# A change to a kernel

A Trainium2 kernel in raw Bass. Each change is traced through the code before it is run; then its result is given, and at the end why.

## The inputs

From the reference program:

~~~python
D_MODEL = 1024
BATCH = 1
SEQ = 256
DEPTH = 2
N_MIXERS = 4
N_META = 16
Q_BLOCK = 128
EPS = 1e-6
POOL_WINDOWS = (2, 4, 8, 16)
N_POOL_GROUPS = len(POOL_WINDOWS)
POOL_GROUP = D_MODEL // N_POOL_GROUPS
N_HEADS = 16
HEAD_DIM = D_MODEL // N_HEADS
MLA_HEADS = 16
MLA_Q_RANK = 384
MLA_KV_RANK = 256
MLA_NOPE = 64
MLA_ROPE = 32
MLA_V = 64
ROPE_THETA = 10000.0
D_FF = ((-(-8 * D_MODEL // 3) + 255) // 256) * 256
DEPTH_2 = 1
GRID_W = 64
CTX_LEN = 256
HEAD_DIM_2 = 64
NA_HEADS = 8
NA_WIDTH = NA_HEADS * HEAD_DIM_2
NA_WIN_H = 8
NA_WIN_W = 16
HY_WIDTH = D_MODEL // 2
HY_ORDER = 2
HY_SHORT = 3
HY_EMB = 33
HY_BANDS = (HY_EMB - 1) // 2
HY_FFN = 64
HY_FAST_DECAY = 0.3
HY_SLOW_DECAY = 1.5
HY_TARGET = 1e-2
HY_FILTER_SCALE = 0.008
HY_PROJ = (HY_ORDER + 1) * HY_WIDTH
FFN_HIDDEN = -(-(8 * D_MODEL) // (3 * 256)) * 256
N_MOD = 6
RMS_EPS = 1e-6
NEG_INF = -1e30
IN_WIDTH = 3 * NA_WIDTH + HY_PROJ + 2 * D_MODEL
_drawn_inputs = setup_inputs
def setup_inputs(seed=0):
    out = dict(first_inputs(seed))
    for name, value in second_inputs(seed + 1).items():
        if name != "x":
            out[name + "_2"] = value
    return out
def setup_inputs(seed=0):
    import zlib
    import numpy as np
    out = dict(_drawn_inputs(seed))
    spreads = {}
    factors = {'norm_mix': 2.685,
     'norm_ffn': 3.273,
     'pool_scale': 3.194,
     'final_norm': 2.719,
     'norm1_g_2': 8.0,
     'norm2_g_2': 31.6,
     'na_rpb_2': 64.0,
     'hy_conv_b_2': 8.0,
     'hy_sin_freq_2': 8.0,
     'final_g_2': 7.871}
    for name, (base, spread) in spreads.items():
        noise = np.random.default_rng([zlib.crc32(name.encode()), seed]).standard_normal(out[name].shape)
        drawn = base * np.exp(spread * noise) if base else spread * noise
        out[name] = __import__('jax').numpy.asarray(drawn.astype(out[name].dtype))
    for name, factor in factors.items():
        out[name] = (out[name] * factor).astype(out[name].dtype)
    return out
~~~

## The kernel

This version passes the check below. Parts that the changes do not touch are left out, as marked.

~~~python
import math
import numpy as np
import concourse.bass as bass
from concourse import mybir
from contextlib import ExitStack
P = 128
D = 1024
KD = D // P
TX = 256
META = 16
TM = TX + META
FF = 2816
KF = FF // P
HEADS = 16
HD = 64
NA_HEADS = 8
NAW = 512
KN = NAW // P
HYW = 512
EPS = 1e-6
# ... lines 21 to 27 stand in the diff
STAGES = [
    ("pool", 2, 8), ("gu0", KF, 16), ("dn0", 16, 11), ("qkv", 12, 16),
    ("o1", 4, 16), ("gu1", KF, 16), ("dn1", 16, 11), ("k2", 2, 16), ("v2", 2, 16), ("q2", 2, 16),
    ("hy", 6, 16), ("gates", 8, 16), ("mix", 4, 16), ("out", 4, 16), ("gu2", KF, 16), ("dn2", 16, 11),
]
NCHUNK = {s: n for s, n, _ in STAGES}
NBLOCK = {s: k for s, _, k in STAGES} | {"q1": 16, "k1": 16, "v1": 16}
FLOW = [s for s, _, _ in STAGES]
ORDER = [n for s in FLOW for n in (("q1", "k1", "v1") if s == "qkv" else (s,))]
PAIR0 = {s: sum(n for _, n, _ in STAGES[:i]) // 2 for i, (s, _, _) in enumerate(STAGES)}
QKV_PAIRS = NCHUNK["qkv"] // 2
WAITED_FOR = ("out",)
HALVES = {16: (8, 8), 11: (6, 5), 8: (4, 4)}
# ... lines 41 to 47 left out
ADA_ORDER = ([(2, k) for k in range(8)] + [(3, k) for k in range(8)] + [(4, k) for k in range(6)]
             + [(0, k) for k in range(8)] + [(1, k) for k in range(8)]
             + [(4, k) for k in range(6, 8)] + [(5, k) for k in range(8)])
# ... lines 51 to 57 stand in the diff
HY_TILES = 2 * NCHUNK["hy"]
MIXER_TILES = HY_TILES + 2 * NCHUNK["gates"]
NA_UNITS = NA_HEADS
# ... lines 61 to 70 left out
def build(nc, A, out):
# ... lines 72 to 79 left out
    with ctx:
        def sb(name, shape, dt=fp32, scope=ctx):
            return scope.enter_context(nc.sbuf_tensor(name, shape, dt))
        def sem(name):
            return ctx.enter_context(nc.semaphore(name))
        def sems(name, n):
            return [sem(f"{name}{i}") for i in range(n)]
# ... lines 87 to 90 left out
        xh = sb("xh", [P, KD, 2 * TM], fp32r)
        xl = sb("xl", [P, KD, 2 * TM], fp32r)
        kre = sb("kre", [P, 2, 2, HYW])
        kim = sb("kim", [P, 2, 2, HYW])
        cosf = sb("cosf", [P, 2, TX])
        sinf = sb("sinf", [P, 2, TX])
        cosi = sb("cosi", [P, 2, TX])
        sini = sb("sini", [P, 2, TX])
        par = sb("par", [P, NPAR])
        ones = sb("ones", [P, P])
        ident = sb("ident", [P, P])
        norm = sb("norm", [P, 4, TM])
        rstd, stat = norm[:, 0, :], norm[:, 1, :]
        sq, ssq = norm[:, 2, :], norm[:, 3, :]
# ... lines 105 to 109 left out
        def col(name, k=0, n=1):
            return par[:, PAR[name][0] + k:PAR[name][0] + k + n]
        def dcol(name, k):
            return par[:, ds(PAR[name][0] + k, 1)]
        def gain_col(name, k):
# ... lines 115 to 142 stand in the diff
            s12 = ExitStack()
            with s12:
                adaw = sb("adaw", [P, 2, D], scope=s12)
# ... lines 146 to 172 left out
            with s3:
# ... lines 174 to 181 left out
                bias = sb("bias", [P, 2, 2, TX], scope=s3)
# ... lines 183 to 200 left out
        banks = ctx.enter_context(nc.psum_tensor("ps", [P, 8, BANK], fp32))
        ps = [banks[:, i, :] for i in range(8)]
# ... lines 203 to 205 left out
        landed = sems("weights_landed", 2)
        qkv_in = sems("qkv_landed", 4)
        split_hi = sem("weights_hi")
        split_lo = sem("weights_lo")
        used = sem("weights_used")
        const_in = sem("const_in")
        param_in = sem("param_in")
        ones_set = sem("ones_set")
        ident_set = sem("ident_set")
# ... lines 215 to 221 stand in the diff
        root_ready = sem("root_ready")
        res = sem("residual_ready")
        squared = sem("squared")
        summed = sem("summed")
# ... lines 226 to 228 left out
        nlo = sem("input_lo")
# ... lines 230 to 240 left out
        at = 0
# ... lines 242 to 244 left out
        for s, sm, base, by in (("pool", res, RES0["pool"], 4), ("dn0", res, RES0["dn0"], 1),
                                ("o1", res, RES0["o1"], 2), ("dn1", res, RES0["dn1"], 1),
                                ("out", res, RES0["out"], 2),
                                ("dn2", res, RES0["dn2"], 1)):
# ... lines 249 to 256 left out
        def load_chunk(s, q, b, first=False):
            i = (q - PAIR0[s]) * 2 + b
            n = NBLOCK[s] * P
            if not first:
                nc.sync.wait_ge(split_lo, 4 * q + (2 * b - 2))
            nc.sync.dma_start(stage[:, b, 0:n], A[f"w_{s}"][ds(i * P, P), :]).then_inc(landed[b], 16)
        def half(s, j):
            first, second = HALVES[NBLOCK[s]]
            return slice(0, first * P) if j == 0 else slice(first * P, (first + second) * P)
        def hi_part(s, q, b, j, first=False, turn=False):
            w = half(s, j)
            if s == "qkv":
                nc.scalar.wait_ge(qkv_in[2 * b + j], 16 * (q - PAIR0["qkv"] + 1))
            elif j == 0:
                before = QKV_PAIRS if PAIR0[s] > PAIR0["qkv"] else 0
                nc.scalar.wait_ge(landed[b], 16 * (q + (1 - before)))
            if not first:
                nc.scalar.wait_ge(used, 4 * q + (2 * b - 2 if turn else 2 * b + j - 3))
            nc.scalar.activation(wh[:, b, w], stage[:, b, w], ACT.Copy).then_inc(split_hi, 1)
        def lo_part(s, q, b, j, first=False, turn=False):
            w = half(s, j)
            nc.vector.wait_ge(split_hi, 4 * q + (2 * b + j + 1))
            nc.vector.tensor_tensor(wl[:, b, w], stage[:, b, w], wh[:, b, w].bitcast(fp32),
                                    ALU.subtract).then_inc(split_lo, 1)
        def tile_done(s, pair, b, j):
            return 4 * pair + (4 * PAIR0[s] + 2 * b + j + 1)
        def through(eng, s, body, part, unroll=1):
# ... lines 284 to 317 left out
        def products(psum, b, blocks, rhs, close=True, first=True, k_wait=None):
            last = None
            for n, (blk, k) in enumerate(zip(blocks, rhs)):
                if k_wait:
                    nc.tensor.wait_ge(k_wait[0], k_wait[1] + n)
                w = slice(blk * P, (blk + 1) * P)
                xhi, xlo = k
                nc.tensor.matmul(psum, wh[:, b, w], xhi, start=first and n == 0, stop=False)
                nc.tensor.matmul(psum, wl[:, b, w], xhi, start=False, stop=False)
                last = nc.tensor.matmul(psum, wh[:, b, w], xlo, start=False,
                                        stop=close and n == len(blocks) - 1)
            return last
        def wide(lo, n, k0=0, k1=KD):
            return [(xh[:, k, lo:lo + n], xl[:, k, lo:lo + n]) for k in range(k0, k1)]
        def two_tiles(s, rhs, n, before=None, k_wait=None, after_first=None):
            def chunk(q, b, drained, kw=None):
                if drained is not None:
                    nc.tensor.wait_ge(*drained)
                for j in range(2):
                    nc.tensor.wait_ge(split_lo, 4 * q + (2 * b + j + 1))
                    products(ps[2 * b + j][:, 0:n], b, range(8 * j, 8 * j + 8), rhs,
                             k_wait=kw if j == 0 else None).then_inc(used, 1)
            q0 = PAIR0[s]
            for b in range(2):
                chunk(q0, b, (before[0], before[1][b]) if before else None, k_wait if b == 0 else None)
                if b == 0 and after_first:
                    after_first()
            pairs = NCHUNK[s] // 2
            if pairs > 1:
                with nc.tensor.Fori(1, pairs) as g:
                    for b in range(2):
                        chunk(g + q0, b, (free[s], (2 * g + (b - 1)) * grows[s] + free0[s]))
        def down(s, f, n):
            q0 = PAIR0[s]
            def pair(q, u, i, waits=(None, None)):
                if i is not None:
                    nc.tensor.wait_ge(free[s], i + free0[s])
                for b in range(2):
                    if waits[b]:
                        nc.tensor.wait_ge(act_lo, waits[b] + KF * f)
                    for j, ks in enumerate((range(0, 6), range(6, 11))):
                        nc.tensor.wait_ge(split_lo, 4 * q + (2 * b + j + 1))
                        products(ps[4 + u][:, 0:n], b, ks,
                                 [(gh[:, 11 * b + k, 0:n], gl[:, 11 * b + k, 0:n]) for k in ks],
                                 first=b == 0 and j == 0, close=b == 1 and j == 1).then_inc(used, 1)
# ... lines 363 to 367 left out
        def norm_sum(n, width):
            nc.tensor.wait_ge(summed, KD + SUM0[n])
            nc.tensor.matmul(ps[6][:, 0:width], ones[:, :], ssq[:, 0:width], start=True, stop=True)\
                .then_inc(stats, 1)
        def norm_sum_in_parts(n, bank, sums, gained, last):
            nc.tensor.wait_ge(summed_gained if gained else summed, KD - 1 + (0 if gained else SUM0[n]))
            nc.tensor.matmul(ps[bank][:, 0:TX], ones[:, :], sums, start=True, stop=False)
            nc.tensor.wait_ge(last_squared, {"dn1": 1, "dn2": 3}[n] + gained)
            nc.tensor.matmul(ps[bank][:, 0:TX], ones[:, :], last, start=False, stop=True).then_inc(stats, 1)
        block = ctx.enter_context(nc.Block())
        sel_in = sem("sel_in")
        mixer_const_in = sem("mixer_const_in")
# ... lines 380 to 401 stand in the diff
        scored = sem("scored")
        soft_ready = sem("sigmoids_ready")
# ... lines 404 to 441 left out
        merged_lo = sem("merged_lo")
        fin_ready = sem("fin_ready")
# ... lines 444 to 465 stand in the diff
                        load_chunk(s, g + PAIR0[s], b)
            def ada(n, b):
                sp.wait_ge(ada_used, n - 1)
                sp.dma_start(adaw[:, b, :], A["w_ada"][ds(n * P, P), :]).then_inc(ada_in[b], 16)
# ... lines 470 to 480 left out
            def chunks_ada(s, start=0, end=None):
                with sp.Fori(start, end or NCHUNK[s] // 2) as g:
                    for b in range(2):
                        load_chunk(s, g + PAIR0[s], b)
# ... lines 485 to 493 stand in the diff
                load_chunk("gu0", PAIR0["gu0"] + 1, b)
            for b in range(2):
                sp.dma_start(adaw[:, b, :], A["w_ada"][b * P:(b + 1) * P, :]).then_inc(ada_in[b], 16)
            chunks_ada("gu0", 2)
            dn("dn0", 22, before=(20, 21))
            def load_qkv(c):
                b = c % 2
                sp.wait_ge(split_lo, 4 * (PAIR0["qkv"] + c // 2) + 2 * b - 2)
                for j in range(2):
                    i, kind = (2 * c + j) // 3, (2 * c + j) % 3
# ... lines 504 to 570 left out
            for k in range(KD):
                sp.wait_ge(fin_ready, k + 1)
                sp.dma_start(out[:, k * TX:(k + 1) * TX], fin[:, k, :]).then_inc(fin_out, 16)
            sp.wait_ge(fin_out, 16 * KD)
        @block.gpsimd
        def _(pool):
            links = [0]
            def link(ins):
                links[0] += 1
                ins.then_inc(glink, 1)
                pool.wait_ge(glink, links[0])
            pool.memset(ones[:, :], 1.0).then_inc(ones_set, 1)
# ... lines 583 to 610 stand in the diff
                    pool.wait_ge(res, k + 1 + RES0[n])
                    hk = h[:, ds(k, 1), 0:width].rearrange("p a t -> p (a t)")
                    pool.tensor_tensor(sq[:, 0:width], hk, hk, ALU.mult).then_inc(squared, 1)
                    pool.wait_ge(squared, k + 1 + SUM0[n])
                    pool.tensor_tensor(ssq[:, 0:width], ssq[:, 0:width], sq[:, 0:width], ALU.add)\
                        .then_inc(summed, 1)
                    pool.wait_ge(summed, k + 1 + SUM0[n])
            def squares_gained(n):
                link(pool.memset(ssq[:, 0:TX], 0.0))
                link(pool.memset(ssg[:, :], 0.0))
                for k in range(KD - 1):
                    pool.wait_ge(res, k + 1 + RES0[n])
# ... lines 623 to 625 left out
                    pool.wait_ge(squared, k + 1 + SUM0[n])
                    pool.tensor_tensor(ssq[:, 0:TX], ssq[:, 0:TX], sq[:, 0:TX], ALU.add).then_inc(summed, 1)
# ... lines 628 to 634 stand in the diff
            squares("o1", TX)
            pool.wait_ge(stats, STAT["ffn1"])
            pool.wait_ge(ctx_in, 16)
            link(pool.memset(ssq[:, 0:TX], 0.0))
# ... lines 639 to 641 left out
            pool.tensor_tensor(gain1[:, 4, :], col("final1", 0, 8), col("final1", 0, 8), ALU.mult).then_inc(ctx_sq, 1)
            pool.wait_ge(ctx_sq, 1)
            pool.wait_ge(stats, STAT["ctx"])
            squares_gained("dn1")
            for i in range(2 * KN):
# ... lines 647 to 649 left out
                src = kxc[:, i, 0:TX] if i < KN else q2[:, i - KN, :]
                dst = src if i < KN else q2r[:, i - KN, :]
# ... lines 652 to 663 left out
            pool.wait_ge(stats, STAT["norm1"])
# ... lines 665 to 667 left out
            pool.wait_ge(stats, STAT["norm2"])
            squares("dn2", TX, KD - 1)
        @block.scalar
        def _(act):
            links = [0]
            def link(ins):
                links[0] += 1
                ins.then_inc(alink, 1)
                act.wait_ge(alink, links[0])
            def root(n, width, dst=rstd):
                act.wait_ge(mean_ready, ROOT[n])
                act.activation(dst[:, 0:width], stat[:, 0:width], ACT.Sqrt).then_inc(root_ready, 1)
# ... lines 680 to 723 stand in the diff
                    m = 2 * pair + b
                    ahead(0)
                    act.wait_ge(scaled, m + (KF * f + 1))
                    act.activation(gate_t[:, b, 0:width], gate_t[:, b, 0:width], ACT.Silu,
                                   **({"bias": gate_t[:, b, width:width + 1]} if shifted else {}))\
                        .then_inc(silu, 1)
                    ahead(1)
                    act.wait_ge(act_ready, m + (KF * f + 1))
                    act.activation(gh[:, ds(m, 1), 0:width], up_t[:, b:b + 1, 0:width], ACT.Copy)\
# ... lines 733 to 741 stand in the diff
                ahead(1)
                if b == 1:
                    next_hi("dn0", pair, "mix1", TM)
            through(act, "dn0", dn0_chunk, hi_part, unroll=2)
            root("attn", TM)
# ... lines 747 to 804 left out
            def modulated(n, src, c0, k, shift):
                act.wait_ge(t_ready[n], k + 1)
                act.activation(xh[:, ds(k, 1), c0:c0 + TX], src[:, ds(k, 1), :], ACT.Identity,
                               bias=shift).then_inc(nhi, 1)
# ... lines 809 to 855 left out
            def hyena_tokens(j):
                act.wait_ge(hy_turned, j + 1)
                dst = ztok[:, j, :] if j < 2 else xtok[:, j - 2, :]
# ... lines 859 to 871 left out
            last = MIXER_TILES - 1
# ... lines 873 to 915 left out
            act.wait_ge(res, KD + RES0["dn2"])
            act.activation(gate_t[:, 0, 0:TX], h[:, KD - 1, 0:TX], ACT.Square).then_inc(last_squared, 1)
            root("final2", TX)
        @block.vector
        def _(dve):
            links = [0]
            def link(ins):
                links[0] += 1
                ins.then_inc(vlink, 1)
                dve.wait_ge(vlink, links[0])
            def inverse_root(n, width, bank=6):
                dve.wait_ge(stats, STAT[n])
                dve.tensor_scalar(stat[:, 0:width], ps[bank][:, 0:width], 1.0 / D, EPS, ALU.mult, ALU.add)\
# ... lines 929 to 939 stand in the diff
                for c in TWO_PI_PARTS:
                    link(dve.scalar_tensor_tensor(out=hx[:, :], in0=hk[:, :], scalar=-c, in1=hx[:, :],
# ... lines 942 to 1009 stand in the diff
                    ins = dve.tensor_tensor(hm, psum, hm, ALU.add)
                else:
                    ins = dve.scalar_tensor_tensor(out=hm, in0=psum, scalar=scale, in1=hm,
                                                   op0=ALU.mult, op1=ALU.add)
                ins.then_inc(res, 1)
                return ins
            def next_lo(n, m, gain, width, at=0):
                dve.wait_ge(nhi, m + 1 + IN0[n])
                hm = h[:, ds(m, 1), 0:width].rearrange("p a t -> p (a t)")
                dve.scalar_tensor_tensor(out=xl[:, ds(m, 1), at:at + width].rearrange("p a t -> p (a t)"), in0=hm,
# ... lines 1020 to 1036 stand in the diff
                                               scalar=0.0, op0=ALU.mult, op1=ALU.add, accum_out=moda[:, b:b + 1])
                if ctx_col is None:
                    ins.then_inc(ada_used, 1)
# ... lines 1040 to 1060 left out
            def hidden_stage(f, width, shifted=False):
# ... lines 1062 to 1092 left out
                last = KF // 2 - 1
# ... lines 1094 to 1151 left out
            def normed(n, dst, src, gain, inverse, k):
                dve.scalar_tensor_tensor(out=flat(dst[:, ds(k, 1), :]), in0=flat(src[:, ds(k, 1), 0:TX]), scalar=gain,
                                         in1=inverse[:, 0:TX], op0=ALU.mult, op1=ALU.mult).then_inc(t_ready[n], 1)
            def normed_lo(n, src, c0, k, shift):
                dve.wait_ge(nhi, k + (1 + IN0[n]))
# ... lines 1157 to 1163 stand in the diff
            inverse_root("attn", TM, 6)
            def ahead_of(n, part):
                at = n + 4
                s = "qkv" if at < 24 else "o1"
                part(s, PAIR0["qkv"] + at // 4, at // 2 % 2, at % 2)
            link(dve.memset(v1e[:, :, :], 0.0))
            link(dve.memset(keep[:, 0:1], 0.0))
            def read_tile(n):
                i, kind = n // 3, n % 3
                p = ps[QKV_BANK(n)]
                dve.wait_ge(used, 4 * PAIR0["qkv"] + n + 1)
# ... lines 1175 to 1234 left out
                    dve.wait_ge(used, tile_done("o1", 0, b, j))
# ... lines 1236 to 1243 left out
                    dve.wait_ge(used, tile_done("o1", 1, b, j))
# ... lines 1245 to 1382 left out
            for b in range(4):
# ... lines 1384 to 1392 left out
                for m in (2 * b, 2 * b + 1):
                    dve.wait_ge(merged_hi, m + 1)
                    dve.tensor_tensor(xl[:, m, 0:TX], ms[:, m % 2, :], xh[:, m, 0:TX].bitcast(fp32),
                                      ALU.subtract).then_inc(merged_lo, 1)
# ... lines 1397 to 1407 left out
            inverse_root("final2", TX)
            for k in range(KD):
                dve.scalar_tensor_tensor(out=fin[:, k, :], in0=h[:, k, 0:TX], scalar=col("final2", k),
                                         in1=rstd[:, 0:TX], op0=ALU.mult, op1=ALU.mult).then_inc(fin_ready, 1)
# ... lines 1412 to 1465 stand in the diff
                width = TX if kind == 0 else TM
                before = [m for m in range(n) if QKV_BANK(m) == QKV_BANK(n)]
# ... lines 1468 to 1471 left out
                pe.wait_ge(split_lo, 4 * PAIR0["qkv"] + n + 1)
                products(ps[QKV_BANK(n)][:, 0:width], b, range(8 * j, 8 * j + 8), wide(0, width),
                         k_wait=(nlo, IN0["dn0"] + 1) if n == 0 else None).then_inc(used, 1)
# ... lines 1475 to 1489 left out
            def turn(p):
# ... lines 1491 to 1848 left out
~~~

## The check

Each version is built for the chip and then run in the instruction-level simulator with its race detector on. The run must end, and the outputs must be finite and agree with the reference within bounds. A version can fail by a data race, a semaphore race, a deadlock, NaN or inf, wrong values, a read of memory that it has not written, or a refusal by the build. The simulator fills memory that was never written with NaN and refuses most reads of bytes that still belong to an earlier tile.

## Change 1, to the kernel above

~~~diff
--- before.py
+++ after.py
@@ -21,7 +21,6 @@
 QSCALE = HD ** -0.5
 NEG_INF = -1e30
 BANK = 512
-TAP_BANKS = ((2, 3), (7, 5))
 ROUNDER = 1.5 * 2.0 ** 23
 TWO_PI_PARTS = (6.28125, 0.0019350051879882812, 3.0199157663e-07)
 ALT = TM
@@ -51,7 +50,7 @@
 STAT = {n: i + 1 for i, n in enumerate(("pool", "ffn0", "attn", "ffn1", "ctx", "final1", "norm1", "norm2", "final2"))}
 ROOT = {n: i + 1 for i, n in enumerate(("pool", "ffn0", "attn", "ffn1", "ctx", "norm1", "final1", "norm2", "final2"))}
 RES0 = {n: KD * i for i, n in enumerate(("pool", "dn0", "o1", "dn1", "out", "dn2"))}
-SUM0 = {"pool": 0, "dn0": 8, "o1": 16, "dn1": 24, "out": 31, "dn2": 39}
+SUM0 = {"dn0": 0, "o1": 8, "dn1": 16, "out": 23, "dn2": 31}
 IN0 = {n: KD * i for i, n in enumerate(("pool", "dn0", "o1", "ctx", "x2", "out"))}
 G1, SH2, SC2A, SH1, SC1, SC2B, G2 = 0, 8, 16, 22, 30, 38, 40
 ADA_AT = {"gu0": (0, 22), "dn0": (22, 8)}
@@ -115,28 +114,26 @@
             return gain1[:, 2, ds(k, 1)] if name == "norm2" else dcol(name, k)
         s0 = ExitStack()
         with s0:
-            a0 = sb("a0", [P, KD, TM + META], scope=s0)
+            y0 = sb("y0", [P, KD, TM + META], scope=s0)
             pa = sb("pa", [P, 2, TM + META], scope=s0)
             pb = sb("pb", [P, 2, TM + META], scope=s0)
-            pooled = sb("pooled", [P, 2, 2, TM], scope=s0)
-            icnt = sb("icnt", [P, 4, TM], scope=s0)
+            mixed = sb("mixed", [P, 2, TM], scope=s0)
+            icnt = sb("icnt", [P, 4, META], scope=s0)
             squares0 = sb("squares0", [P, KD, TM], scope=s0)
             zt = sb("zt", [33, TX], scope=s0)
             hw1 = sb("hw1", [33, HD], scope=s0)
             hw2 = sb("hw2", [HD, HD], scope=s0)
-            hw3 = sb("hw3", [HD, 4 * HYW], scope=s0)
+            hw3 = sb("hw3", [HD + 1, 4 * HYW], scope=s0)
             hpar = sb("hpar", [HD, 3], scope=s0)
+            hshift = sb("hshift", [HD, 1], scope=s0)
             hx = sb("hx", [HD, TX], scope=s0)
             hk = sb("hk", [HD, TX], scope=s0)
+            hturn = sb("hturn", [HD, TX], scope=s0)
             hid = sb("hid", [HD, 2, TX], scope=s0)
-            decay = sb("decay", [P, 2, 2, HYW], scope=s0)
-            fpart = sb("fpart", [P, 2, 2, HYW], scope=s0)
-            gsum = sb("gsum", [P, 2, 2, HYW], scope=s0)
-            gdif = sb("gdif", [P, 2, 2, HYW], scope=s0)
-            hbias = sb("hbias", [P, 2, HYW], scope=s0)
-        room = squares0[:, :, :].rearrange("p k t -> p (k t)")
-        late_a, late_b = (room[:, j * 2 * (TM + META):(j + 1) * 2 * (TM + META)].rearrange("p (j t) -> p j t", j=2)
-                          for j in range(2))
+            hzero = sb("hzero", [HD + 1, P], scope=s0)
+            wboth = sb("wboth", [HD, 2, 2 * HYW], scope=s0)
+            decay = sb("decay", [P, 2, HYW], scope=s0)
+            gboth = sb("gboth", [P, 2, 2, 2, HYW], scope=s0)
         after_start = ExitStack()
         with after_start:
             hc = sb("hc", [P, KD, TX], scope=after_start)
@@ -215,7 +212,7 @@
         vlink = sem("vector_link")
         alink = sem("scalar_link")
         glink = sem("gpsimd_link")
-        h_in = sem("h_in")
+        h_in = sems("h_in", 2)
         sq0_ready = sem("squares0_ready")
         stats = sem("stats")
         mean_ready = sem("mean_ready")
@@ -380,22 +377,23 @@
         ctx_in = sem("ctx_in")
         bias_in = sems("bias_in", 2)
         z_proj = sem("filter_hidden")
+        z_arg = sem("filter_second_arg")
         z_red = sem("filter_arg")
         z_sin = sem("filter_sin")
+        hshift_set = sem("filter_shift")
+        hzero_set = sem("filter_zero_row")
+        hzero_hid = sem("filter_zero_hidden")
+        wboth_set = sem("tap_weights_joined")
         f_out = sem("filter_taps")
         f_read = sem("filter_taps_read")
-        g_ready = sem("filter_sums")
-        k_out = sem("spectrum_re_out")
-        k_re = sem("spectrum_re")
-        k_im = sem("spectrum_im")
-        k_out_im = sem("spectrum_im_out")
+        k_out = sem("spectrum_out")
+        k_read = sem("spectrum_stored")
         filter_in = sem("filter_in")
         taps_in = sem("tap_weights_in")
-        a0_ready = sem("first_normed")
-        late_ready = sem("last_group_pooled")
-        pooled_ready = sem("pooled_ready")
-        pooled_hi = sem("pooled_hi")
-        pooled_lo = sem("pooled_lo")
+        pool_hi = sem("pool_input_hi")
+        pool_lo = sem("pool_input_lo")
+        pool_read = sem("pool_read")
+        sq1_ready = sem("squares1_ready")
         qkv_read = sem("qkv_read")
         v_turned = sem("v_turned")
         v_act = sem("v_tokens")
@@ -444,22 +442,23 @@
         fin_out = sem("fin_out")
         @block.sync
         def _(sp):
+            for j in range(2):
+                sp.dma_start(h[:, 4 * j:4 * j + 4, :],
+                             A["h0"][:, 4 * j * TM:(4 * j + 4) * TM].rearrange("p (k t) -> p k t", k=4)).then_inc(h_in[j], 16)
             for dst, src in ((zt, "zt"), (hw1, "hw1"), (hpar, "hpar"), (hw2, "hw2")):
                 sp.dma_start(dst[:, :], A[src]).then_inc(filter_in, 16)
-            sp.dma_start(h[:, :, :], A["h0"].rearrange("p (k t) -> p k t", k=KD)).then_inc(h_in, 16)
             sp.dma_start(par[:, :], A["par"]).then_inc(param_in, 16)
-            sp.dma_start(hw3[:, :], A["hw3"]).then_inc(taps_in, 16)
-            sp.dma_start(decay[:, :, :, :], A["decay"].rearrange("p (a b c) -> p a b c", a=2, b=2)).then_inc(taps_in, 16)
-            for dst, src in ((icnt[:, :, :], A["icnt"].rearrange("p (k t) -> p k t", k=4)),
+            for b in range(2):
+                load_chunk("pool", 0, b, first=True)
+            sp.dma_start(hw3[0:HD, :], A["hw3"]).then_inc(taps_in, 16)
+            sp.dma_start(hw3[HD:HD + 1, 2 * HYW:4 * HYW], A["hbias"].rearrange("(o a) b -> o (a b)", o=1)).then_inc(taps_in, 16)
+            sp.dma_start(decay[:, :, :], A["decay"][:, 0:2 * HYW].rearrange("p (b c) -> p b c", b=2)).then_inc(taps_in, 16)
+            for dst, src in ((icnt[:, :, :], A["icnt"].rearrange("p (k t) -> p k t", k=4)[:, :, TX:TM]),
                              (cosf[:, :, :], A["cosf"].rearrange("p (a b) -> p a b", a=2)),
                              (sinf[:, :, :], A["sinf"].rearrange("p (a b) -> p a b", a=2)),
-                             (hbias[:, :, :], A["hbias"].rearrange("a b -> (a b)").partition_broadcast(P)
-                              .rearrange("p (a b) -> p a b", a=2))):
+                             (cosi[:, :, :], A["cosi"].rearrange("p (a b) -> p a b", a=2)),
+                             (sini[:, :, :], A["sini"].rearrange("p (a b) -> p a b", a=2))):
                 sp.dma_start(dst, src).then_inc(const_in, 16)
-            for b in range(2):
-                load_chunk("pool", 0, b, first=True)
-            for dst, src in ((cosi, "cosi"), (sini, "sini")):
-                sp.dma_start(dst[:, :, :], A[src].rearrange("p (a b) -> p a b", a=2)).then_inc(const_in, 16)
             def chunks(s):
                 with sp.Fori(0, NCHUNK[s] // 2) as g:
                     for b in range(2):
@@ -485,9 +484,9 @@
                         ada(2 * g + (ADA_AT[s][0] + b - 2), b)
             for b in range(2):
                 load_chunk("gu0", PAIR0["gu0"], b)
-            sp.wait_ge(k_re, 4)
-            sp.wait_ge(k_im, 4)
-            sp.wait_ge(pooled_lo, 4)
+            sp.wait_ge(k_read, 8)
+            sp.wait_ge(res, KD + RES0["pool"])
+            sp.wait_ge(stats, STAT["ffn0"])
             sp.dma_start(cvec[:, :, :], A["cc"].rearrange("a b -> (a b)").partition_broadcast(P)
                          .rearrange("p (a b) -> p a b", a=2)).then_inc(cvec_in, 16)
             for b in range(2):
@@ -583,28 +582,20 @@
             link(pool.memset(ident[:, :], 0.0))
             pool.affine_select(out=ident[:, :], in_=ident[:, :], compare_op=ALU.not_equal, fill=1.0,
                                base=0, pattern=[[-1, P]], channel_multiplier=1).then_inc(ident_set, 1)
-            def tap_sums(i):
-                pool.wait_ge(f_read, 2 * (i + 1))
-                one, other = fpart[:, i % 2, 0, :], fpart[:, i % 2, 1, :]
-                pool.tensor_tensor(gsum[:, i // 2, i % 2, :], one, other, ALU.add)
-                pool.tensor_tensor(gdif[:, i // 2, i % 2, :], one, other, ALU.subtract).then_inc(g_ready, 1)
-            tap_sums(0)
-            tap_sums(1)
-            pool.wait_ge(a0_ready, 1)
-            src, width = a0[:, 6:8, :], TM + META
-            for i in range(4):
-                width -= 1 << i
-                dst = (late_a, late_b)[i % 2]
-                link(pool.tensor_tensor(dst[:, :, 0:width], src[:, :, 0:width],
-                                        src[:, :, (1 << i):(1 << i) + width], ALU.add))
-                src = dst
-                if i in (1, 3):
-                    tap_sums(2 + i // 2)
-            pool.wait_ge(const_in, 16 * 6)
-            for j in range(2):
-                link(pool.tensor_tensor(late_a[:, j, 0:TM], src[:, j, 0:TM], icnt[:, 3, :], ALU.mult))
-            pool.tensor_tensor(late_b[:, :, 0:TM], late_a[:, :, 0:TM], a0[:, 6:8, 0:TM], ALU.subtract)\
-                .then_inc(late_ready, 1)
+            pool.memset(hzero[HD:HD + 1, :], 1.0).then_inc(hzero_set, 1)
+            pool.wait_ge(filter_in, 16 * 4)
+            pool.tensor_scalar(hshift[:, :], hpar[:, 1:2], hpar[:, 2:3], None, ALU.mult).then_inc(hshift_set, 1)
+            pool.wait_ge(z_arg, 1)
+            link(pool.tensor_scalar(hk[:, :], hx[:, :], 1.0 / (2 * math.pi), ROUNDER, ALU.mult, ALU.add))
+            link(pool.tensor_scalar(hk[:, :], hk[:, :], -ROUNDER, None, ALU.add))
+            for c in TWO_PI_PARTS:
+                link(pool.tensor_scalar(hturn[:, :], hk[:, :], -c, None, ALU.mult))
+                link(pool.tensor_tensor(hx[:, :], hx[:, :], hturn[:, :], ALU.add))
+            pool.tensor_scalar(hx[:, :], hx[:, :], 3.1415925, -3.1415925, ALU.min, ALU.max).then_inc(z_red, 1)
+            pool.wait_ge(taps_in, 16 * 3)
+            for n, op in enumerate((ALU.add, ALU.subtract)):
+                pool.tensor_tensor(wboth[:, n, :], hw3[0:HD, 0:2 * HYW], hw3[0:HD, 2 * HYW:4 * HYW], op)\
+                    .then_inc(wboth_set, 1)
             def squares(n, width, count=KD):
                 link(pool.memset(ssq[:, 0:width], 0.0))
                 with pool.Fori(0, count) as k:
@@ -628,7 +619,6 @@
                     pool.wait_ge(summed, k + 1 + SUM0[n])
                     link(pool.tensor_scalar(sq[:, 0:TX], sq[:, 0:TX], gain1[:, 4, k:k + 1], None, ALU.mult))
                     pool.tensor_tensor(ssg[:, :], ssg[:, :], sq[:, 0:TX], ALU.add).then_inc(summed_gained, 1)
-            squares("pool", TM)
             pool.wait_ge(stats, STAT["ffn0"])
             squares("dn0", TM)
             pool.wait_ge(stats, STAT["attn"])
@@ -680,44 +670,55 @@
             def sine(i):
                 act.wait_ge(z_red, i + 1)
                 act.activation(hid[:, i, :], hx[:, :], ACT.Sin).then_inc(z_sin, 1)
-            def pooled_lead(g):
-                if g < 3:
-                    act.wait_ge(pooled_ready, g + 1)
-                    src = pooled[:, g % 2, :, :]
-                else:
-                    act.wait_ge(late_ready, 1)
-                    src = late_b[:, :, 0:TM]
-                act.activation(xh[:, 2 * g:2 * g + 2, ALT:ALT + TM], src, ACT.Copy).then_inc(pooled_hi, 1)
-            def spectrum_im(i):
-                act.wait_ge(k_out_im, i + 1)
-                act.activation(kim[:, i // 2, i % 2, :], ps[4 + i][:, :], ACT.Copy).then_inc(k_im, 1)
-            sine(0)
-            act.wait_ge(h_in, 16)
-            for k in range(KD):
-                act.activation(squares0[:, k, :], h[:, k, :], ACT.Square).then_inc(sq0_ready, 1)
-            sine(1)
-            root("pool", TM)
-            for b in range(2):
-                for j in range(2):
-                    hi_part("pool", 0, b, j, first=True)
-            pooled_lead(0)
-            pooled_lead(1)
-            spectrum_im(0)
-            spectrum_im(1)
-            pooled_lead(2)
-            pooled_lead(3)
-            spectrum_im(2)
-            spectrum_im(3)
             def next_hi(n, m, gain, width, at=0):
                 act.wait_ge(res, m + 1 + RES0[n])
                 act.activation(xh[:, ds(m, 1), at:at + width], h[:, ds(m, 1), 0:width], ACT.Copy,
                                scale=gain_col(gain, m)).then_inc(nhi, 1)
-            def pool_chunk(pair, b, u, ahead):
+            def pool_input_hi(k):
+                act.activation(xh[:, k, ALT:ALT + TM], h[:, k, :], ACT.Copy, scale=col("mix0", k)).then_inc(pool_hi, 1)
+            def spectrum_stored(i):
+                act.wait_ge(k_out, i + 1)
+                o, part, f = i // 4, i // 2 % 2, i % 2
+                act.activation((kre, kim)[part][:, o, f, :], ps[i][:, :], ACT.Copy).then_inc(k_read, 1)
+            def gate_input(m):
+                next_hi("pool", m, "ffn0", TM)
+                act.activation(squares0[:, m, :], h[:, m, :], ACT.Square).then_inc(sq1_ready, 1)
+            for k in range(KD):
+                if k % 4 == 0:
+                    act.wait_ge(h_in[k // 4], 16)
+                act.activation(squares0[:, k, :], h[:, k, :], ACT.Square).then_inc(sq0_ready, 1)
+            act.wait_ge(param_in, 16)
+            for k in range(4):
+                pool_input_hi(k)
+            sine(0)
+            for k in range(4, KD):
+                pool_input_hi(k)
+            act.wait_ge(hshift_set, 1)
+            act.wait_ge(z_proj, 2)
+            act.activation(hx[:, :], ps[5][0:HD, 0:TX], ACT.Identity, scale=hpar[:, 2:3], bias=hshift[:, :])\
+                .then_inc(z_arg, 1)
+            for b in range(2):
                 for j in range(2):
-                    next_hi("pool", 4 * b + 2 * j, "ffn0", TM)
-                    next_hi("pool", 4 * b + 2 * j + 1, "ffn0", TM)
-                    ahead(j)
-            through(act, "pool", pool_chunk, hi_part)
+                    hi_part("pool", 0, b, j, first=True)
+            root("pool", TM)
+            sine(1)
+            act.wait_ge(z_sin, 2)
+            act.activation(hzero[0:HD, :], hid[:, 1, TX - 1:TX].to_broadcast([HD, P]), ACT.Copy, scale=-1.0)\
+                .then_inc(hzero_hid, 1)
+            act.preload_act_table(ACT.Sqrt)
+            for b in range(2):
+                for j in range(2):
+                    hi_part("gu0", PAIR0["gu0"], b, j, turn=True)
+            for m in range(2):
+                gate_input(m)
+            for m in range(2, 4):
+                gate_input(m)
+            for i in range(4):
+                spectrum_stored(i)
+            for m in range(4, KD):
+                gate_input(m)
+            for i in range(4, 8):
+                spectrum_stored(i)
             def hidden_stage(f, width, shifted=False):
                 s = f"gu{f}"
                 def chunk(pair, b, u, ahead):
@@ -733,9 +734,9 @@
                         .then_inc(act_hi, 1)
                 act.preload_act_table(ACT.Silu)
                 through(act, s, chunk, hi_part)
+            root("ffn0", TM)
             act.wait_ge(cvec_in, 16)
             act.activation(cvec[:, :, :], cvec[:, :, :], ACT.Silu).then_inc(cvec_ready, 1)
-            root("ffn0", TM)
             hidden_stage(0, TM)
             def dn0_chunk(pair, b, u, ahead):
                 ahead(0)
@@ -929,11 +930,9 @@
                     .then_inc(mean_ready, 1)
                 dve.wait_ge(root_ready, ROOT[n])
                 link(dve.reciprocal(rstd[:, 0:width], rstd[:, 0:width]))
-            def sine_argument(i):
-                dve.wait_ge(z_proj, i + 1)
-                if i:
-                    dve.wait_ge(z_sin, i)
-                link(dve.tensor_scalar(hx[:, :], ps[i][0:HD, 0:TX], hpar[:, i:i + 1], hpar[:, 2:3],
+            def first_sine_argument():
+                dve.wait_ge(z_proj, 1)
+                link(dve.tensor_scalar(hx[:, :], ps[4][0:HD, 0:TX], hpar[:, 0:1], hpar[:, 2:3],
                                        ALU.add, ALU.mult))
                 link(dve.tensor_scalar(hk[:, :], hx[:, :], 1.0 / (2 * math.pi), ROUNDER, ALU.mult, ALU.add))
                 link(dve.tensor_scalar(hk[:, :], hk[:, :], -ROUNDER, None, ALU.add))
@@ -942,68 +941,35 @@
                                                   op0=ALU.mult, op1=ALU.add))
                 dve.tensor_scalar(hx[:, :], hx[:, :], 3.1415925, -3.1415925, ALU.min, ALU.max).then_inc(z_red, 1)
             def taps(i):
-                for d in range(2):
-                    dve.wait_ge(f_out, 2 * i + d + 1)
-                    if i >= 2 and d == 0:
-                        dve.wait_ge(g_ready, i - 1)
-                    dve.tensor_tensor(fpart[:, i % 2, d, :], ps[TAP_BANKS[i % 2][d]][:, :], decay[:, d, i % 2, :],
-                                      ALU.mult).then_inc(f_read, 1)
-            def spectrum_re(i):
-                dve.wait_ge(k_out, i + 1)
-                dve.tensor_tensor(kre[:, i // 2, i % 2, :], ps[i][:, :], hbias[:, i // 2, :], ALU.add)\
-                    .then_inc(k_re, 1)
-            def window_means(g):
-                src, width = a0[:, 2 * g:2 * g + 2, :], TM + META
+                dve.wait_ge(f_out, i + 1)
+                dve.tensor_tensor(gboth[:, i // 4, i % 2, i // 2 % 2, :], ps[i][:, :], decay[:, i // 2 % 2, :],
+                                  ALU.mult).then_inc(f_read, 1)
+            def pool_input_lo(k):
+                dve.wait_ge(pool_hi, k + 1)
+                dve.scalar_tensor_tensor(out=xl[:, k, ALT:ALT + TM], in0=h[:, k, :], scalar=col("mix0", k),
+                                         in1=xh[:, k, ALT:ALT + TM].bitcast(fp32), op0=ALU.mult, op1=ALU.subtract)\
+                    .then_inc(pool_lo, 1)
+            def pool_scaled(m):
+                dve.wait_ge(used, m // 2 + 1)
+                dve.scalar_tensor_tensor(out=y0[:, m, 0:TM], in0=ps[m][:, 0:TM], scalar=col("pscale", m),
+                                         in1=rstd[:, :], op0=ALU.mult, op1=ALU.mult).then_inc(pool_read, 1)
+            def pool_mixed(g):
+                w = 2 << g
+                src, width = y0[:, 2 * g:2 * g + 2, :], TM + META
+                dve.wait_ge(pool_read, 2 * g + 2)
                 for i in range(g + 1):
                     width -= 1 << i
                     dst = (pa, pb)[i % 2]
                     link(dve.tensor_tensor(dst[:, :, 0:width], src[:, :, 0:width],
                                            src[:, :, (1 << i):(1 << i) + width], ALU.add))
                     src = dst
-                dst = (pa, pb)[(g + 1) % 2]
-                for j in range(2):
-                    link(dve.tensor_tensor(dst[:, j, 0:TM], src[:, j, 0:TM], icnt[:, g, :], ALU.mult))
-                if g >= 2:
-                    dve.wait_ge(pooled_lo, g - 1)
-                dve.tensor_tensor(pooled[:, g % 2, :, :], dst[:, :, 0:TM], a0[:, 2 * g:2 * g + 2, 0:TM],
-                                  ALU.subtract).then_inc(pooled_ready, 1)
-            def pooled_rest(g):
-                dve.wait_ge(pooled_hi, g + 1)
-                dve.tensor_tensor(xl[:, 2 * g:2 * g + 2, ALT:ALT + TM],
-                                  pooled[:, g % 2, :, :] if g < 3 else late_b[:, :, 0:TM],
-                                  xh[:, 2 * g:2 * g + 2, ALT:ALT + TM].bitcast(fp32), ALU.subtract)\
-                    .then_inc(pooled_lo, 1)
-            dve.memset(a0[:, :, TM:TM + META], 0.0)
-            dve.wait_ge(filter_in, 16 * 4)
-            sine_argument(0)
-            sine_argument(1)
-            inverse_root("pool", TM, 6)
-            dve.wait_ge(param_in, 16)
-            dve.wait_ge(taps_in, 16 * 2)
-            taps(0)
-            taps(1)
-            for k in range(KD):
-                ins = dve.scalar_tensor_tensor(out=a0[:, k, 0:TM], in0=h[:, k, :], scalar=col("mix0", k),
-                                               in1=rstd[:, :], op0=ALU.mult, op1=ALU.mult)
-            ins.then_inc(a0_ready, 1)
-            dve.wait_ge(a0_ready, 1)
-            dve.wait_ge(const_in, 16 * 6)
-            for b in range(2):
-                for j in range(2):
-                    lo_part("pool", 0, b, j)
-            window_means(0)
-            taps(2)
-            pooled_rest(0)
-            window_means(1)
-            taps(3)
-            pooled_rest(1)
-            spectrum_re(0)
-            spectrum_re(1)
-            window_means(2)
-            spectrum_re(2)
-            spectrum_re(3)
-            pooled_rest(2)
-            pooled_rest(3)
+                link(dve.scalar_tensor_tensor(out=src[:, :, TX:TM], in0=src[:, :, TX:TM], scalar=float(w),
+                                              in1=icnt[:, g:g + 1, :].to_broadcast([P, 2, META]),
+                                              op0=ALU.mult, op1=ALU.mult))
+                link(dve.scalar_tensor_tensor(out=mixed[:, :, :], in0=src[:, :, 0:TM], scalar=1.0 / w,
+                                              in1=h[:, 2 * g:2 * g + 2, :], op0=ALU.mult, op1=ALU.add))
+                dve.tensor_tensor(h[:, 2 * g:2 * g + 2, :], mixed[:, :, :], y0[:, 2 * g:2 * g + 2, 0:TM], ALU.subtract)\
+                    .then_inc(res, 2)
             def residual(n, m, psum, width, scale=None):
                 hm = h[:, ds(m, 1), 0:width].rearrange("p a t -> p (a t)")
                 if scale is None:
@@ -1020,17 +986,41 @@
                                          scalar=gain_col(gain, m),
                                          in1=xh[:, ds(m, 1), at:at + width].rearrange("p a t -> p (a t)").bitcast(fp32),
                                          op0=ALU.mult, op1=ALU.subtract).then_inc(nlo, 1)
-            def pool_chunk(pair, b, u, ahead):
-                for j in range(4):
-                    if j % 2 == 0:
-                        dve.wait_ge(used, tile_done("pool", 0, b, j // 2))
-                    residual("pool", 4 * b + j, ps[4 * b + j][:, 0:TM], TM, col("pscale", 4 * b + j))
-                for j in range(4):
-                    dve.wait_ge(res, 4 * b + j + 1 + RES0["pool"])
-                    next_lo("pool", 4 * b + j, "ffn0", TM)
-                    if j % 2:
-                        ahead(j // 2)
-            through(dve, "pool", pool_chunk, lo_part)
+            dve.memset(y0[:, :, TM:TM + META], 0.0)
+            dve.wait_ge(filter_in, 16 * 4)
+            first_sine_argument()
+            dve.wait_ge(param_in, 16)
+            for k in range(KD):
+                pool_input_lo(k)
+            for b in range(2):
+                for j in range(2):
+                    lo_part("pool", 0, b, j)
+            inverse_root("pool", TM, 7)
+            for m in range(KD):
+                pool_scaled(m)
+            dve.wait_ge(const_in, 16 * 5)
+            dve.wait_ge(taps_in, 16 * 3)
+            pool_mixed(0)
+            for i in range(3):
+                taps(i)
+            for m in range(2):
+                next_lo("pool", m, "ffn0", TM)
+            taps(3)
+            pool_mixed(1)
+            for i in range(4, 6):
+                taps(i)
+            for m in range(2, 4):
+                next_lo("pool", m, "ffn0", TM)
+            for i in range(6, 8):
+                taps(i)
+            pool_mixed(2)
+            lo_part("gu0", PAIR0["gu0"], 0, 0)
+            for m in range(4, 6):
+                next_lo("pool", m, "ffn0", TM)
+            pool_mixed(3)
+            for m in range(6, 8):
+                next_lo("pool", m, "ffn0", TM)
+            lo_part("gu0", PAIR0["gu0"], 0, 1)
             def modulate_tile(n, q, b, ctx_col=None):
                 dve.wait_ge(ada_in[b], 16 * (q + 1))
                 ins = dve.tensor_tensor_reduce(out=dump[:, 0, :], in0=adaw[:, b, :], in1=cvec[:, 0, :], scale=1.0,
@@ -1157,7 +1147,9 @@
                 dve.scalar_tensor_tensor(out=flat(xl[:, ds(k, 1), c0:c0 + TX]), in0=flat(src[:, ds(k, 1), :]),
                                          scalar=shift, in1=flat(xh[:, ds(k, 1), c0:c0 + TX]).bitcast(fp32),
                                          op0=ALU.add, op1=ALU.subtract).then_inc(nlo, 1)
-            inverse_root("ffn0", TM, 6)
+            inverse_root("ffn0", TM, 4)
+            for j in range(2):
+                lo_part("gu0", PAIR0["gu0"], 1, j)
             dve.wait_ge(cvec_ready, 1)
             hidden_stage(0, TM)
             down_stage("dn0", TM, "mix1", ADA_AT["dn0"][0], 0)
@@ -1412,54 +1404,51 @@
         @block.tensor
         def _(pe):
             pe.wait_ge(filter_in, 16 * 4)
-            pe.matmul(ps[0][0:HD, 0:TX], hw1[:, :], zt[:, :], start=True, stop=True).then_inc(z_proj, 1)
-            pe.wait_ge(z_sin, 1)
-            pe.matmul(ps[1][0:HD, 0:TX], hw2[:, :], hid[:, 0, :], start=True, stop=True).then_inc(z_proj, 1)
+            pe.matmul(ps[4][0:HD, 0:TX], hw1[:, :], zt[:, :], start=True, stop=True).then_inc(z_proj, 1)
             pe.wait_ge(ones_set, 1)
             for k in range(KD):
                 pe.wait_ge(sq0_ready, k + 1)
-                ins = pe.matmul(ps[6][:, 0:TM], ones[:, :], squares0[:, k, :], start=k == 0, stop=k == KD - 1)
+                ins = pe.matmul(ps[7][:, 0:TM], ones[:, :], squares0[:, k, :], start=k == 0, stop=k == KD - 1)
+                if k == 4:
+                    pe.wait_ge(z_sin, 1)
+                    pe.matmul(ps[5][0:HD, 0:TX], hw2[:, :], hid[:, 0, :], start=True, stop=True).then_inc(z_proj, 1)
             ins.then_inc(stats, 1)
+            for m in range(KD):
+                g, b, j = m // 2, m // 4, m % 4
+                if m == 5:
+                    pe.wait_ge(z_arg, 1)
+                if m == 7:
+                    pe.wait_ge(mean_ready, ROOT["pool"])
+                pe.wait_ge(split_lo, g + 1)
+                pe.wait_ge(pool_lo, 2 * g + 2)
+                last = products(ps[m][:, 0:TM], b, (2 * j, 2 * j + 1), wide(ALT, TM, 2 * g, 2 * g + 2))
+                if m % 2:
+                    last.then_inc(used, 1)
+            pe.wait_ge(wboth_set, 2)
             pe.wait_ge(z_sin, 2)
-            pe.wait_ge(taps_in, 16 * 2)
-            for i in range(4):
-                o, t = i // 2, i % 2
-                for d in range(2):
-                    if i >= 2:
-                        pe.wait_ge(f_read, 2 * i + d - 3)
-                    pe.matmul(ps[TAP_BANKS[i % 2][d]][:, :], hid[:, 1, t * P:(t + 1) * P],
-                              hw3[:, (2 * d + o) * HYW:(2 * d + o + 1) * HYW], start=True, stop=True)\
-                        .then_inc(f_out, 1)
-            pe.wait_ge(const_in, 16 * 6)
-            for o in range(2):
-                pe.wait_ge(g_ready, 2 * o + 2)
-                pe.wait_ge(f_read, 8 if o else 4)
-                for mat, src, bank0, done in ((cosf, gsum, 0, k_out), (sinf, gdif, 4, k_out_im)):
-                    for f in range(2):
-                        bank = bank0 + 2 * o + f
-                        if bank == 5:
-                            pe.wait_ge(f_read, 8)
-                        if bank == 6:
-                            pe.wait_ge(mean_ready, ROOT["pool"])
-                        for t in range(2):
-                            ins = pe.matmul(ps[bank][:, :], mat[:, t, f * P:(f + 1) * P], src[:, o, t, :],
-                                            start=t == 0, stop=t == 1)
-                        ins.then_inc(done, 1)
-            for b in range(2):
-                pe.wait_ge((k_re, k_im)[b], 4)
-                for j in range(4):
-                    g = 2 * b + j // 2
-                    if j % 2 == 0:
-                        pe.wait_ge(split_lo, g + 1)
-                        pe.wait_ge(pooled_lo, g + 1)
-                    last = products(ps[4 * b + j][:, 0:TM], b, (2 * j, 2 * j + 1), wide(ALT, TM, 2 * g, 2 * g + 2))
-                    if j % 2:
-                        last.then_inc(used, 1)
-            def stats_pool():
-                pe.wait_ge(summed, KD + RES0["pool"])
-                pe.wait_ge(res, 8 + RES0["pool"])
-                pe.matmul(ps[6][:, 0:TM], ones[:, :], ssq[:, :], start=True, stop=True).then_inc(stats, 1)
-            two_tiles("gu0", wide(0, TM), TM, (res, (4, 8)), (nlo, IN0["pool"] + 1), stats_pool)
+            for i in range(8):
+                o, t, kind = i // 4, i // 2 % 2, i % 2
+                pe.wait_ge(pool_read, i + 1)
+                pe.matmul(ps[i][:, :], hid[:, 1, t * P:(t + 1) * P], wboth[:, kind, o * HYW:(o + 1) * HYW],
+                          start=True, stop=True).then_inc(f_out, 1)
+            pe.wait_ge(const_in, 16 * 5)
+            pe.wait_ge(hzero_set, 1)
+            pe.wait_ge(hzero_hid, 1)
+            for i in range(8):
+                o, part, f = i // 4, i // 2 % 2, i % 2
+                pe.wait_ge(f_read, 4 * o + 4)
+                for t in range(2):
+                    ins = pe.matmul(ps[i][:, :], (cosf, sinf)[part][:, t, f * P:(f + 1) * P], gboth[:, o, part, t, :],
+                                    start=t == 0, stop=part == 1 and t == 1)
+                if part == 0:
+                    ins = pe.matmul(ps[i][:, :], hzero[:, :], hw3[:, (2 + o) * HYW:(3 + o) * HYW], start=False, stop=True)
+                ins.then_inc(k_out, 1)
+            pe.wait_ge(k_read, 5)
+            for k in range(KD):
+                pe.wait_ge(sq1_ready, k + 1)
+                ins = pe.matmul(ps[4][:, 0:TM], ones[:, :], squares0[:, k, :], start=k == 0, stop=k == KD - 1)
+            ins.then_inc(stats, 1)
+            two_tiles("gu0", wide(0, TM), TM, (k_read, (2, 4)), (nlo, IN0["pool"] + 1))
             down("dn0", 0, TM)
             def qkv_tile(n):
                 q, b, j, kind = PAIR0["qkv"] + n // 4, n // 2 % 2, n % 2, n % 3
~~~

### Trace

1. Hunks in order.
- `TAP_BANKS` goes; `SUM0` loses "pool" and shifts down by 8.
- Scope `s0`: new `y0`, `mixed`, `hshift`, `hturn`, `hzero` [65,128], `wboth`, `gboth`; `hw3` has 65 rows; `icnt` is [P,4,16]; `decay` halves.
- `h_in` becomes two semaphores; the filter and pool semaphores are renamed or new.
- Sync: `h` in two DMAs, `taps_in` 3 DMAs, `const_in` 5; the gate before `cvec` is `k_read` 8, `res` 8, `stats` 2.
- GpSimd: `hzero` row 64, `hshift`, second sine reduction on `hx`/`hk`/`hturn`, `wboth`; `squares("pool")` goes.
- Scalar: squares, `pool_input_hi`, `hx` from `ps[5]`, `hzero`, explicit gu0 `hi_part`, `gate_input`, `spectrum_stored`; `root("ffn0")` moves up.
- Vector: `pool_input_lo`, `pool_scaled`, `pool_mixed` writing `h`, `taps`, gu0 `lo_part`; statistics from banks 7 and 4.
- Tensor: banks 0 to 7 are used in turn by pool products, taps, spectra; ffn0 statistics in bank 4.

2. Counts. `taps_in` 48 and `const_in` 80 match the DMAs. `summed`: dn0 8, o1 8, dn1 7, out 8 give bases 0, 8, 16, 23, 31. `res` gets 4×2 = 8, matching `RES0["dn0"]`. `z_red` gets 1 from Vector, then 1 from GpSimd behind `z_arg`; `z_arg` follows `sine(0)` on Scalar through `z_proj` 2, which follows `z_sin` 1. The order of increments is forced.

3. `hx`. Scalar overwrites it after `wait_ge(z_proj, 2)`; that matmul waited `z_sin` 1, so the first sine has finished reading. GpSimd waits `z_arg`, links every step but the last, and `sine(1)` waits `z_red` 2. GpSimd touches no PSUM. Closed.

4. Banks for pool products. Does m=4 overwrite `ps[4]` before Vector reads it? `pool_lo` increments follow the linked read in `first_sine_argument`. m=5 waits `z_arg`, m=7 waits `mean_ready` 1. `pool_scaled(m)` waits `used` m//2+1, given at odd m. Tap i waits `pool_read` i+1; spectrum i waits `f_read` 4 or 8, covering tap read i. Statistics into `ps[4]` wait `k_read` 5, which is the read of bank 4; `two_tiles` waits `k_read` 2 for banks 0,1 and 4 for banks 2,3. The interleaved `ps[5]` start inside the `ps[7]` group is another bank.

5. `h` overwritten by `pool_mixed(g)`. Earlier Scalar readers: squares (through `stats` 1, waited in `inverse_root`) and `pool_input_hi` (through `pool_hi`). Vector's own `pool_input_lo` read of `h[k]` sits behind `pool_lo`, waited by Tensor before `used`. `next_lo` has no `res` wait, but `nhi` comes from `next_hi`, which waits `res` m+1. `squares0` rewritten in `gate_input` follows `root("pool")`, hence `stats` 1.

6. Reuse of `pa`, `pb`, `mixed` between groups. Chain steps are linked. The final subtraction of group g reads `mixed` unlinked. g=0: `next_lo(0)` waits `nhi` 1 ← `res` 1, before group 1. g=1: `next_lo(2)`. g=2: `next_lo(4)` precedes group 3. All three ordered. `pb` columns read stay within `width`: g=3 gives 287, 285, 281, 273, and 273 ≥ 272.

7. `y0[:, :, TM:TM+META]`: memset without increment, read in `pool_mixed` on the same engine. The Trainium skill, page "VectorE: DVE Perf Modes", warns that a same-engine read after write needs a semaphore or an intervening op; linked instructions of `first_sine_argument` lie between.

8. Deadlock test. Scalar issues all four gu0 `hi_part` with `turn=True`: waits `used` ≥ 4+2b−2, so 2 and 4, given by pool products, which need from Scalar only earlier work (`z_arg` and pool `hi_part` among it). `landed[b]` 32 needs `split_lo` 2 and 4, from the pool `lo_part`. `wh[:,0]` is read by m=0..3 (`used` 2), `wh[:,1]` by m=4..7 (`used` 4): overwrites are covered. `gate_input(2,3)` needs `res` 4; `pool_mixed(1)` follows `taps(3)`, needing only `f_out`. `spectrum_stored(0..3)` needs `f_read` 4 and `hzero_hid`, set earlier. `gate_input(4..7)` needs `res` 6, 8: `pool_mixed(2)` follows `next_lo(2,3)` and `taps(7)`; `next_lo(4,5)` gets `nhi` 6 before Scalar waits on `res` 7. No cycle there.

9. After the prologue. Tensor: statistics need `k_read` 5 and `sq1_ready` 8, then `stats` 2. Vector `inverse_root("ffn0")` gives `mean_ready` 2; Scalar `root("ffn0")` now precedes the `cvec_in` wait. Sync waits `k_read` 8, `res` 8, `stats` 2, all reachable. Vector then gives `split_lo` 7, 8 for b=1. Does `through` repeat pair 0 of gu0's parts? Its body is left out; the removed `pool_chunk` supplied them via `ahead`, four in number, and four are now explicit on each engine.

10. Does the Sync gate cover every reader of the `s0` bytes reused by `cvec`, `adaw`? `k_read` 8 covers `gboth`, `hw3`, `hzero`, `wboth`, `decay`, `hid`; `res` 8 covers `y0`, `pa`, `pb`, `mixed`, `icnt`; `stats` 2 covers `squares0`. `gate_t`, `up_t`, `gh` are allocated in lines left out; their first writes follow `stats` 2, and Vector's follow `res` and, through `root_ready` 2, `spectrum_stored(7)`. `rstd` rewritten by `root("ffn0")` follows `pool_scaled` via `mean_ready` 2.

11. Values of the pool. The removed code normalised, pooled along tokens, multiplied by weights and `pscale`. Pooling is per channel along tokens and the matmul is per token, so they commute; `rstd` per token is applied before pooling. h + mean − y is formed. For columns 0..255 the factor is 1/w; for 256..271 it is w·icnt/w = icnt. With zeros padded above column 272, only the last w−1 ≤ 15 columns have short windows, inside the 16 kept; the contents of `icnt` are host-side and not printed.

12. Values of the filter. `hx` = ps·freq + bias·freq equals (ps+bias)·freq. `wboth` holds forward ± backward weights; `gboth[o, kind, t]` uses `decay[:, t]`, and the spectrum reads `gboth[:, o, part, t]`: indices agree. The removed code had a separate `decay[:, d]` per direction; now direction 0 serves both. The correction is `hzero` = −`hid[:, 1, TX-1]` times the backward weights plus row 64 (1.0 × `hbias`), added to every real frequency. This cancels one backward tap, provided that tap enters with decay 1 and cosine 1, which is the position-zero tap. In natural order that is column 0; column 255 is right only if `zt` is reversed, as the forward-looking pool windows indicate for tokens. The layouts of `zt`, `decay`, `cosf` are not printed, so this neither closes nor shows a fault.

13. Unwritten bytes and legality. `hw3[64, 0:1024]` is never written; `wboth` reads rows 0..63 only, the bias matmul reads columns 1024..2047. `hzero` row 64 starts at a quadrant boundary, waited by `hzero_set`. `hpar` for Scalar's scale is ordered through `hshift_set`. GpSimd's `hshift` uses a pointer scalar, a form it already runs with `gain1`, both operands starting at partition 0. Space in `s0` shrinks overall.

14. Weighing. No wait cycle, unordered access or unwritten read follows from the printed lines. The open point is the column `TX - 1` and the shared decay of step 12, which would give wrong values. The riskiest new access is the in-place write of `h` and reuse of `mixed`, closed by `dve.wait_ge(nhi, ...)` behind `act.wait_ge(res, ...)`. The version is expected to pass.

Verdict before the run: it passes the check (chance of passing: 66 in 100).

### Result

The version failed with a data race.

~~~text
RaceCondition: Serialization hazard (Pool instruction with Q7 core 4 writing SBUF partitions 64-79 then Pool instruction with Q7 core 0 writing SBUF partitions 64-79): the earlier instruction is Pool instruction #8 and engine Pool is only synchronized with Pool instructions through #6 when the current instruction issues; two Q7 cores both reading, or both writing, the same 16 SBUF partitions at the same time can corrupt data and hang the Pool engine (seen on trn2 hardware). Make the Pool engine wait for the earlier instruction's completion before it issues the current one.
Earlier instruction:
I-752 :  PL TensorScalarAffineSelect out=[dt.float32@ident_set:[[128, 128], [1, 128]]] in=[R[Pool_val_1065353216_753], dt.float32@ident_set:[[128, 128], [1, 128]]] base=0 pattern=[[-1, 128]] channel_multiplier=1 compare_op=AluOpType.not_equal fill_value=nan  update:S[ident_set]++1
Current instruction:
I-755 :  PL Memset out=[dt.float32@hzero_set+8192:[[128, 1], [1, 128]]] mode=Const constant=1065353216  update:S[filter_zero_row]++1
~~~

## Trying a fix

The message names two Pool writes with no completion wait between them. The earlier, Pool instruction #8, is the `affine_select` into all 128 partitions of `ident`; its Q7 core 4 serves partitions 64-79. The current one is the change's `pool.memset(hzero[HD:HD + 1, :], 1.0)`. `HD` is 64, and cores are counted from the operand's start partition, so core 0 serves that row. Core 0 can begin it while core 4 still writes the same 16 partitions; different tensors do not help. `link` on the first `ident` memset leaves Pool synchronized only through #6. The repair can supply the completion of #8 before the new memset. `ident_set` already signals it, so one wait suffices. The later printed `hshift`, `hx`, `hk`, `hturn` and `wboth` instructions start at partition 0 and stop at 63, and the linked ones come before the next full-height Pool write.

~~~diff
--- before.py
+++ after.py
@@ -583,4 +583,5 @@
             pool.affine_select(out=ident[:, :], in_=ident[:, :], compare_op=ALU.not_equal, fill=1.0,
                                base=0, pattern=[[-1, P]], channel_multiplier=1).then_inc(ident_set, 1)
+            pool.wait_ge(ident_set, 1)
             pool.memset(hzero[HD:HD + 1, :], 1.0).then_inc(hzero_set, 1)
             pool.wait_ge(filter_in, 16 * 4)
~~~

`ident_set` reaches 1 only when the `affine_select` has completed on every core, so core 0 cannot meet core 4 on partitions 64-79. The wait depends only on an earlier Pool instruction, so it adds no cycle, and it changes no count or space. What remains is what the early stop may have hidden: the column `TX - 1` and the shared `decay`, whose host layouts are not printed, and orderings in left-out lines. These keep the chance short of certain. Chance of passing: 80 in 100.

The patched version passed the check.

The run confirms that `pool.wait_ge(ident_set, 1)` before the `hzero` memset is enough for this check; the patched version was not run on a chip. It cures the fault and keeps the change whole. It gives up the overlap of `affine_select` with the memset. The same memset on Vector, beside the one of `y0`, would be another place. That `link` leaves GpSimd synchronized through #6 is likely: the printed code does not number instructions.

## Why change 1 failed

The deciding rule comes from the message: two Q7 cores must not both read, or both write, one group of 16 partitions at the same time, even in different tensors, unless the later instruction waits for the earlier one's completion.

Before the change, `tap_sums(0)` followed the `affine_select`, also without an `ident_set` wait. Its operands started at partition 0 and spanned all 128, so each core kept its own group.

The message reports corruption and hangs seen on trn2. The Trainium skill, page "GPSIMD Engine Reference", agrees that consecutive GpSimd instructions are no barrier between cores.

The trace in hindsight. Step 13 reached the line and closed it: "`hzero` row 64 starts at a quadrant boundary, waited by `hzero_set`." It checked the start partition's legality and the Tensor consumer, and did not ask whether the write needs an order against its GpSimd neighbour. No step looked at the instruction before it.

The printed code showed `affine_select` incrementing `ident_set` with no GpSimd wait on it, directly followed by the only printed GpSimd operand that starts away from partition 0. That pair deserved a question.

Step 14's "No wait cycle, unordered access or unwritten read follows" is false for this pair. The counts of steps 2 and 8 recount correctly. Step 12's open point, `TX - 1` and the shared `decay`, was no fault under the check: the patched version keeps those lines and agrees with the reference in the simulator.

To carry over. Where two GpSimd instructions have operands with different start partitions, count the Q7 cores from each operand's start. If different cores both write, or both read, one 16-partition group, even in different tensors, check that GpSimd waits for the completion of the earlier instruction before it issues the later one. The instruction that starts away from partition 0 may be either of the two.
